# Reordering the seven block products of the second layer's down-projection and reworking the last block's output sums

A Trainium2 kernel in Tile, reviewed for correctness before it was run.

## The reference

~~~python
import jax, jax.numpy as jnp
from jax import lax
import numpy as np
D_MODEL = 1024
BATCH = 1
SEQ = 512
DEPTH = 2
GRID_W = 64
CTX_LEN = 256
FOUR_GROUPS = 4
FOUR_GC = D_MODEL // 8
FOUR_WIDTH = FOUR_GROUPS * FOUR_GC
NA_HEADS = 8
NA_HEAD_DIM = D_MODEL // 16
NA_WIDTH = NA_HEADS * NA_HEAD_DIM
NA_WIN_ROWS = 8
NA_WIN_COLS = 16
POOL_SIZES = (2, 4, 8, 16)
POOL_GC = D_MODEL // len(POOL_SIZES)
MLP_HIDDEN = 4 * D_MODEL
N_MOD = 6
RMS_EPS = 1e-6
N_EVEN = (DEPTH + 1) // 2
N_ODD = DEPTH // 2
kernel_name = "hybrid_fnet_natten_pool_dit_block"
def rms_norm(x, g):
    xf = x.astype(jnp.float32)
    y = xf * lax.rsqrt(jnp.mean(xf * xf, axis=-1, keepdims=True) + RMS_EPS)
    return (y * g.astype(jnp.float32)).astype(x.dtype)
def modulate(xn, shift, scale):
    return xn * (1.0 + scale) + shift
def sq_relu_mlp(u, w1, w2):
    a = jnp.maximum(u @ w1, 0.0)
    return (a * a) @ w2
def fourier_mix(f, w_four):
    B, N, _ = f.shape
    fg = f.reshape(B, N, FOUR_GROUPS, FOUR_GC).transpose(0, 2, 1, 3)
    mixed = jnp.fft.fft2(fg.astype(jnp.float32), norm="ortho").real.astype(f.dtype)
    out = jnp.einsum('bgnc,gcd->bngd', mixed, w_four)
    return out.reshape(B, N, FOUR_WIDTH)
def neighbourhood_attention(q, k, v, k_ctx, v_ctx, rpb):
    B, N, H, dh = q.shape
    rows = N // GRID_W
    wr = min(NA_WIN_ROWS, rows)
    def to_grid(a):
        return a.reshape(B, rows, GRID_W, H, dh).transpose(0, 3, 1, 2, 4)
    qg, kg, vg = to_grid(q), to_grid(k), to_grid(v)
    r = jnp.arange(rows)
    row_start = jnp.clip(r - wr // 2, 0, rows - wr)
    row_idx = row_start[:, None] + jnp.arange(wr)[None, :]
    kb = kg[:, :, row_idx]
    vb = vg[:, :, row_idx]
    cidx = jnp.arange(GRID_W)
    col_start = jnp.clip(cidx - NA_WIN_COLS // 2, 0, GRID_W - NA_WIN_COLS)
    col_mask = (cidx[None, :] >= col_start[:, None]) & (cidx[None, :] < col_start[:, None] + NA_WIN_COLS)
    dr = row_idx - r[:, None] + (NA_WIN_ROWS - 1)
    dc = jnp.clip(cidx[None, :] - cidx[:, None] + (NA_WIN_COLS - 1), 0, 2 * NA_WIN_COLS - 2)
    bias = rpb[:, dr[:, None, :, None], dc[None, :, None, :]]
    scale = dh ** -0.5
    s_win = jnp.einsum('bhrqd,bhrjkd->bhrqjk', qg, kb).astype(jnp.float32) * scale + bias.astype(jnp.float32)
    s_win = jnp.where(col_mask[:, None, :], s_win, -jnp.inf)
    s_win = s_win.reshape(B, H, rows, GRID_W, wr * GRID_W)
    s_ctx = jnp.einsum('bhrqd,blhd->bhrql', qg, k_ctx).astype(jnp.float32) * scale
    p = jax.nn.softmax(jnp.concatenate([s_win, s_ctx], axis=-1), axis=-1)
    p_win = p[..., :wr * GRID_W].reshape(B, H, rows, GRID_W, wr, GRID_W).astype(v.dtype)
    p_ctx = p[..., wr * GRID_W:].astype(v.dtype)
    o = jnp.einsum('bhrqjk,bhrjkd->bhrqd', p_win, vb) + jnp.einsum('bhrql,blhd->bhrqd', p_ctx, v_ctx)
    return o.transpose(0, 2, 3, 1, 4).reshape(B, N, H * dh)
def context_attention(qc, kc, vc):
    B, L, H, dh = qc.shape
    s = jnp.einsum('blhd,bmhd->bhlm', qc, kc).astype(jnp.float32) * (dh ** -0.5)
    p = jax.nn.softmax(s, axis=-1).astype(vc.dtype)
    return jnp.einsum('bhlm,bmhd->blhd', p, vc).reshape(B, L, H * dh)
def split_heads(a):
    return a.reshape(a.shape[0], a.shape[1], NA_HEADS, NA_HEAD_DIM)
def even_mixer(u, uc, w_in, w_four, q_g, k_g, rpb, w_out, update_ctx):
    p = u @ w_in
    f, q, k, v = jnp.split(p, [FOUR_WIDTH, FOUR_WIDTH + NA_WIDTH, FOUR_WIDTH + 2 * NA_WIDTH], axis=-1)
    q = rms_norm(split_heads(q), q_g)
    k = rms_norm(split_heads(k), k_g)
    v = split_heads(v)
    kvc = uc @ w_in[:, FOUR_WIDTH + NA_WIDTH:]
    kc, vc = jnp.split(kvc, [NA_WIDTH], axis=-1)
    kc = rms_norm(split_heads(kc), k_g)
    vc = split_heads(vc)
    o_four = fourier_mix(f, w_four)
    o_na = neighbourhood_attention(q, k, v, kc, vc, rpb)
    y = jnp.concatenate([o_four, o_na], axis=-1) @ w_out
    if not update_ctx:
        return y, None
    fc, qc = jnp.split(uc @ w_in[:, :FOUR_WIDTH + NA_WIDTH], [FOUR_WIDTH], axis=-1)
    qc = rms_norm(split_heads(qc), q_g)
    yc = jnp.concatenate([fourier_mix(fc, w_four), context_attention(qc, kc, vc)], axis=-1) @ w_out
    return y, yc
def multiscale_pool(u):
    N = u.shape[1]
    uf = u.astype(jnp.float32)
    zeros = jnp.zeros((uf.shape[0], 1, uf.shape[2]), jnp.float32)
    cs = jnp.concatenate([zeros, jnp.cumsum(uf, axis=1)], axis=1)
    t = jnp.arange(N)
    outs = []
    for gi, w in enumerate(POOL_SIZES):
        sl = slice(gi * POOL_GC, (gi + 1) * POOL_GC)
        lo = jnp.clip(t - w // 2, 0, N)
        hi = jnp.clip(t + w - w // 2, 0, N)
        csg = cs[..., sl]
        s = jnp.take(csg, hi, axis=1) - jnp.take(csg, lo, axis=1)
        cnt = (hi - lo).astype(jnp.float32)[None, :, None]
        outs.append(s / cnt - uf[..., sl])
    return jnp.concatenate(outs, axis=-1).astype(u.dtype)
def pool_mixer(u, w_pool, pool_scale):
    B, N, _ = u.shape
    pooled = multiscale_pool(u).reshape(B, N, len(POOL_SIZES), POOL_GC)
    y = jnp.einsum('bngc,gcd->bngd', pooled, w_pool).reshape(B, N, D_MODEL)
    return y * pool_scale
def setup_inputs(seed: int = 0) -> dict:
    key = jax.random.key(seed)
    ks = jax.random.split(key, 20)
    f32 = jnp.float32
    n = lambda k, s: jax.random.normal(k, s, f32)
    return {
        "x": n(ks[0], (BATCH, SEQ, D_MODEL)),
        "c": n(ks[1], (BATCH, D_MODEL)),
        "ctx": n(ks[2], (BATCH, CTX_LEN, D_MODEL)),
        "c_ctx": n(ks[3], (D_MODEL,)),
        "w_mod": n(ks[4], (DEPTH, D_MODEL, N_MOD * D_MODEL)) * D_MODEL ** -0.5,
        "b_mod": n(ks[5], (DEPTH, N_MOD * D_MODEL)) * 0.02,
        "norm1_g": 1.0 + 0.02 * n(ks[6], (DEPTH, D_MODEL)),
        "norm2_g": 1.0 + 0.02 * n(ks[7], (DEPTH, D_MODEL)),
        "w_in_even": n(ks[8], (N_EVEN, D_MODEL, FOUR_WIDTH + 3 * NA_WIDTH)) * D_MODEL ** -0.5,
        "w_four": n(ks[9], (N_EVEN, FOUR_GROUPS, FOUR_GC, FOUR_GC)) * FOUR_GC ** -0.5,
        "q_norm_g": 1.0 + 0.02 * n(ks[10], (N_EVEN, NA_HEAD_DIM)),
        "k_norm_g": 1.0 + 0.02 * n(ks[11], (N_EVEN, NA_HEAD_DIM)),
        "rpb": 0.1 * n(ks[12], (N_EVEN, NA_HEADS, 2 * NA_WIN_ROWS - 1, 2 * NA_WIN_COLS - 1)),
        "w_out_even": n(ks[13], (N_EVEN, FOUR_WIDTH + NA_WIDTH, D_MODEL)) * (FOUR_WIDTH + NA_WIDTH) ** -0.5,
        "w_pool": n(ks[14], (N_ODD, len(POOL_SIZES), POOL_GC, POOL_GC)) * POOL_GC ** -0.5,
        "pool_scale": 1.0 + 0.1 * n(ks[15], (N_ODD, D_MODEL)),
        "w_mlp1": n(ks[16], (DEPTH, D_MODEL, MLP_HIDDEN)) * D_MODEL ** -0.5,
        "w_mlp2": n(ks[17], (DEPTH, MLP_HIDDEN, D_MODEL)) * MLP_HIDDEN ** -0.5,
    }
def reference(x, c, ctx, c_ctx, w_mod, b_mod, norm1_g, norm2_g, w_in_even, w_four, q_norm_g, k_norm_g,
              rpb, w_out_even, w_pool, pool_scale, w_mlp1, w_mlp2):
    h, hc = x, ctx
    sc = jax.nn.silu(c)
    scc = jax.nn.silu(c_ctx)
    for l in range(DEPTH):
        update_ctx = any(j % 2 == 0 for j in range(l + 1, DEPTH))
        need_ctx_in = (l % 2 == 0) or update_ctx
        mod = (sc @ w_mod[l] + b_mod[l])[:, None, :]
        sh1, sc1, g1, sh2, sc2, g2 = jnp.split(mod, N_MOD, axis=-1)
        u = modulate(rms_norm(h, norm1_g[l]), sh1, sc1)
        if need_ctx_in:
            mod_c = scc @ w_mod[l] + b_mod[l]
            csh1, csc1, cg1, csh2, csc2, cg2 = jnp.split(mod_c, N_MOD, axis=-1)
            uc = modulate(rms_norm(hc, norm1_g[l]), csh1, csc1)
        if l % 2 == 0:
            e = l // 2
            y, yc = even_mixer(u, uc, w_in_even[e], w_four[e], q_norm_g[e], k_norm_g[e], rpb[e],
                               w_out_even[e], update_ctx)
        else:
            o = l // 2
            y = pool_mixer(u, w_pool[o], pool_scale[o])
            yc = pool_mixer(uc, w_pool[o], pool_scale[o]) if update_ctx else None
        h = h + g1 * y
        h = h + g2 * sq_relu_mlp(modulate(rms_norm(h, norm2_g[l]), sh2, sc2), w_mlp1[l], w_mlp2[l])
        if update_ctx:
            hc = hc + cg1 * yc
            hc = hc + cg2 * sq_relu_mlp(modulate(rms_norm(hc, norm2_g[l]), csh2, csc2), w_mlp1[l], w_mlp2[l])
    return h
_drawn_inputs = setup_inputs
def setup_inputs(seed=0):
    import zlib
    import numpy as np
    out = dict(_drawn_inputs(seed))
    spreads = {}
    factors = {'norm1_g': 6.137, 'norm2_g': 2.75, 'q_norm_g': 8.0, 'k_norm_g': 8.0, 'rpb': 8.0}
    for name, (base, spread) in spreads.items():
        noise = np.random.default_rng([zlib.crc32(name.encode()), seed]).standard_normal(out[name].shape)
        drawn = base * np.exp(spread * noise) if base else spread * noise
        out[name] = __import__('jax').numpy.asarray(drawn.astype(out[name].dtype))
    for name, factor in factors.items():
        out[name] = (out[name] * factor).astype(out[name].dtype)
    return out
~~~

## The kernel before

This version passed the check below.

Parts that the change does not touch are left out, as marked.

~~~python
from contextlib import ExitStack
import numpy as np
import concourse.bass as bass
import concourse.tile as tile
from concourse import mybir
from concourse._compat import with_exitstack
F32 = mybir.dt.float32
F32R = mybir.dt.float32r
AF = mybir.ActivationFunctionType
ALU = mybir.AluOpType
AX = mybir.AxisListType
PSUM = bass.MemoryType.PSUM
DRAM = bass.MemoryType.DRAM
P = 128
D = 1024
KT = D // P
N = 512
L = 256
H = 8
HALF = 256
EPS = 1e-6
NEG = -1.0e30
C_ID = 0
C_ONE = 128
C_MASK = 256
C_W = 400
BANDS = [(0, 0, 120), (112, 120, 232), (224, 232, 344), (336, 344, 456), (384, 456, 512)]
BAND_W = 288
@with_exitstack
def body(ctx: ExitStack, tc: tile.TileContext, x, c, cx, c_ctx, w_mod, b_mod, norm1_g, norm2_g,
# ... lines 31 to 33 left out
    cp = ctx.enter_context(tc.tile_pool(name="cp", bufs=1))
    tp = ctx.enter_context(tc.tile_pool(name="tp", bufs=4))
    pp = ctx.enter_context(tc.tile_pool(name="pp", bufs=1, space=PSUM))
    dp = ctx.enter_context(tc.tile_pool(name="dp", bufs=1, space=DRAM))
    PB = {"s": 3, "t": 2, "m": 3}
# ... lines 39 to 42 left out
    def small(s, w):
        return cp.tile([P, w], F32, tag=nm("c" + s), name=nm(s))
    def tmp(s, w, bufs=4):
        return tp.tile([P, w], F32, tag=f"{s}{w}", name=nm(s), bufs=bufs)
    def bank(tag, s):
        return pp.tile([P, 512], F32, tag=tag, name=nm(s), bufs=PB[tag])
    class Slots:
        def __init__(self, stack, name, sizes):
            self.p = stack.enter_context(tc.tile_pool(name=name, bufs=1))
            self.sizes = sizes
        def __call__(self, tag, s, dt=F32, shape=(P, 512)):
            return self.p.tile(list(shape), dt, tag=tag, name=nm(s), bufs=self.sizes[tag])
# ... lines 55 to 68 left out
    def split(src, hi, lo, eng=None):
        nc.scalar.copy(hi, src)
        (eng or nc.vector).tensor_tensor(lo, src, hi.bitcast(F32), op=ALU.subtract)
    def mm3(ps, lh, ll, rh, rl, start, stop):
        nc.tensor.matmul(ps, lh, rh, start=start, stop=False)
# ... lines 74 to 76 left out
    hp = ctx.enter_context(tc.tile_pool(name="hp", bufs=1))
    HT = hp.tile([P, KT, N], F32, name="h")
# ... lines 79 to 81 left out
    class Feed:
        def __init__(self, nr):
# ... lines 84 to 86 left out
            self.wait = {"w": [], "m": []}
            self.last, self.gap = 0.0, 2.5
            self.halves, self.ready = [], {}
            self.fin = None
# ... lines 91 to 106 left out
        def load(self, n=None):
            while self.loaded < len(self.items) and (n is None or n > 0):
                it = self.items[self.loaded]
                role = it[6] if it[0] == "w" else None
# ... lines 111 to 135 left out
                self.loaded += 1
                if n is not None:
                    n -= 1
        def one(self, kind, auto=True, eng=None):
            if not self.wait[kind]:
                return False
            it = self.wait[kind][0]
            _, key, _, shape, raw, _ = it[0:6]
            if kind == "w":
# ... lines 145 to 156 left out
                def low():
                    (eng or nc.vector).tensor_tensor(lo, raw, hi.bitcast(F32), op=ALU.subtract)
                    if id(it) in self.chain:
                        after = self.chain.pop(id(it))
# ... lines 161 to 172 left out
            else:
# ... lines 174 to 176 left out
                if auto:
                    self.load()
            return True
        def lows(self):
            while self.due:
                self.due.pop(0)[1]()
        def beat(self):
            self.lows()
            for kind in ("w", "m"):
                if not (self.hold and kind == "w") and self.wait[kind] and pe[0] - self.wait[kind][0][5] > 4.0:
                    if kind == "w":
                        self.one("w", eng=self.eng)
                    elif self.wait["m"][0][1][2] == 0 and self.fin:
                        pass
                    elif pe[0] - self.last > (min(self.gap, 2.0) if self.wait["m"][0][1][0:2] == (0, 5) and self.gap < 100 else self.gap):
                        self.one("m")
                        self.last = pe[0]
        def get(self, key):
            while self.lag and key not in self.seen:
# ... lines 196 to 213 left out
        def mac(self, key, w):
            l, v, k = key
            if k == 0:
                if self.fin:
                    self.finish()
                self.acc = tp.tile([P, D], F32, tag="macc", name=nm("macc"), bufs=1)
# ... lines 220 to 225 left out
        def finish(self):
# ... lines 227 to 230 left out
            for g in range(4):
                nc.tensor.matmul(ps[32 * g:32 * g + 32, 0:256], ones[:, 0:32], self.acc[:, 256 * g:256 * g + 256],
                                 start=True, stop=True, tile_position=(0, 32 * g))
            ms = tp.tile([P, 256], F32, tag="ms", name=nm("ms"), bufs=2)
            nc.vector.tensor_copy(ms, ps[:, 0:256])
            later(lambda: self.columns(l, v, ms), 7.0 if l or v == 5 else 1.5)
        def row(self, l, v):
            pss = [bank("t", "pmv") for _ in range(2)]
            for ps, hf in zip(pss, range(2)):
                nc.tensor.matmul(ps, ones, self.acc[:, 512 * hf:512 * hf + 512], start=True, stop=True)
            r = tp.tile([P, D], F32, tag="macc", name=nm("mrow"), bufs=1)
            nc.sync.dma_start(r, b_mod[l:l + 1, D * v:D * (v + 1)].to_broadcast([P, D]))
# ... lines 243 to 261 left out
    W = Feed(5)
    W.pool(ctx, "wx", 5)
    O = Slots(ctx, "ox", {"o": 10})
    mix = ctx.enter_context(ExitStack())
    A = Slots(mix, "ax", {"a": 22})
    ph1 = mix.enter_context(ExitStack())
    B = Slots(ph1, "bx", {"b": 27, "ft": 1})
# ... lines 269 to 301 left out
    kc = cp.tile([P, C_W], F32, name="kc")
# ... lines 303 to 352 left out
    def nat_squares(tiles):
        n = len(tiles)
        ss = tp.tile([P, 2, n], F32, tag=f"ssn{n}", name=nm("ssn"), bufs=1)
# ... lines 356 to 388 left out
    md = [cp.tile([P, 2, 2, 2], F32, name=f"md{j}") for j in range(4)]
# ... lines 390 to 395 left out
    def mod_out(ps):
        ms = tp.tile([P, 256], F32, tag="ms", name=nm("ms"), bufs=2)
# ... lines 398 to 423 left out
    def make_u(k):
# ... lines 425 to 427 left out
        nc.vector.tensor_scalar(to_tiles(u), from_grid(nt[k]), sc, sh, op0=ALU.mult, op1=ALU.add)
        nc.vector.tensor_tensor(ul[k], u, uh[k].bitcast(F32), op=ALU.subtract)
    def u_mm(ps, piece, k, t):
        hi, lo = piece
# ... lines 432 to 454 left out
    def step(j, between=None):
        kp = W.get(("k", j))
        if j == 0:
            for a, b in ((uh, 0), (ul, 0), (uh, 1)):
                for t in range(4):
                    nc.tensor.matmul(kps[t], a[0][:, t * P:(t + 1) * P], kp[b][:, 0, :], start=(a is uh and b == 0),
                                     stop=False)
        else:
# ... lines 463 to 531 left out
    def stacked(ps, r, t):
# ... lines 533 to 535 left out
        for a in range(2):
            s = O("o", "ks", F32R, (P, 4, 2, 64))
            src = heads(kn)[:, 4 * a:4 * a + 4, :]
            nc.scalar.copy(s[:, :, 0, :], src)
            nc.gpsimd.tensor_tensor(s[:, :, 1, :], src, s[:, :, 0, :].bitcast(F32), op=ALU.subtract)
            res.append(s)
        return res
# ... lines 543 to 586 left out
    def uc_b(k2):
        ucl[k2] = B("b", "ucl", F32R, (P, 2, L))
        nc.vector.tensor_tensor(ucl[k2], ucs[k2], uch[k2].bitcast(F32), op=ALU.subtract)
    V = [A("a", "V") for _ in range(4)]
    def context(i):
# ... lines 592 to 629 left out
    dtab = dp.tile([8, 16, 15, 48], F32, name="dtab")
# ... lines 631 to 662 left out
    def channel_tables():
        for dst, e in ((ag, 0), (bg, 1)):
            ps = bank("s", "pab")
            nc.tensor.matmul(ps, ftab[5][:, e * P:(e + 1) * P], w4, start=True, stop=True)
            if e:
                nc.vector.tensor_copy(dst, ps)
# ... lines 669 to 671 left out
    def fold(g, ps):
# ... lines 673 to 677 left out
        nc.vector.tensor_copy(fe[:, 0:257:256], f[:, 0:257:256])
        nc.vector.tensor_tensor(fo[:, 1:256], f[:, 1:256], f[:, 511:256:-1], op=ALU.subtract)
        later(lambda: channels(g, fe, fo), 3.5)
    def channels(g, fe, fo):
        pe_, po = bank("s", "pfe"), bank("s", "pfo")
        for s in range(3):
            nc.tensor.matmul(pe_[:, s * P:(s + 1) * P], fe[:, s * P:(s + 1) * P], ag[:, g * P:(g + 1) * P], start=True, stop=True)
        for s in range(2):
            nc.tensor.matmul(po[:, s * P:(s + 1) * P], fo[:, s * P:(s + 1) * P], bg[:, g * P:(g + 1) * P], start=True, stop=True)
        fa, fs = B("b", "fa"), B("b", "fs")
        nc.scalar.copy(fa[:, 0:384], pe_[:, 0:384])
        nc.scalar.copy(fs[:, 0:256], po[:, 0:256])
        later(lambda: positions(g, fa, fs), 2.0)
    def positions(g, fa, fs):
# ... lines 692 to 697 left out
        nc.scalar.copy(os_[:, 0:257], pO[:, 0:257])
        nc.vector.tensor_tensor(xo[:, 0:257], pE[:, 0:257], os_[:, 0:257], op=ALU.subtract)
        nc.vector.tensor_tensor(xo[:, 511:256:-1], pE[:, 1:256], os_[:, 1:256], op=ALU.add)
        xoh[g], xol[g] = O("o", "xoh", F32R), O("o", "xol", F32R)
# ... lines 702 to 752 left out
    WIN = [(0, 256), (0, 384), (128, 512), (256, 512)]
# ... lines 754 to 803 left out
    C = Slots(mix, "cx", {"q": 6, "qd": 1, "tb": 1, "t1": 2, "t2": 2, "pw": 6, "pc": 3, "pt": 6, "pu": 6, "ov": 1})
# ... lines 805 to 820 left out
    def q_low(h, ps):
        ql[h] = C("q", "ql", F32R)
        nc.vector.scalar_tensor_tensor(ql[h], ps, qk, qh[h].bitcast(F32), op0=ALU.mult, op1=ALU.subtract)
    def score_mm(ps, h, i, keys):
        qs = slice(i * P, (i + 1) * P)
        nc.tensor.matmul(ps, qh[h][:, qs], keys, start=True, stop=False)
        nc.tensor.matmul(ps, ql[h][:, qs], keys, start=False, stop=True)
        pe[0] += 2 * ps.shape[-1] / 2400.0
    def scores(h, a, what):
# ... lines 830 to 901 left out
    def sums(p):
        pr = bank("t", "prl")
        for i in range(4):
            for hd in range(2):
                nc.tensor.matmul(pr[64 * hd:64 * hd + 64, i * P:(i + 1) * P],
                                 st[2 * p + hd][2][:, i:i + 1].to_broadcast([P, 64]), ident, start=True, stop=True,
                                 tile_position=(0, 64 * hd))
        return pr
    def finish(p, pr):
# ... lines 911 to 918 left out
        def fourth():
            nc.vector.tensor_tensor(grid(aol[p]), o.rearrange("p (i r c) -> p r i c", i=4, r=8), grid(aoh[p]).bitcast(F32),
                                    op=ALU.subtract)
        nc.scalar.copy(o, pr)
        return [second, third, fourth]
# ... lines 924 to 941 left out
    plan = ["o . . ooo . o o",
# ... lines 943 to 949 left out
            "p pn n n . n ."]
    W.slow, W.eng = True, nc.gpsimd
    for s in range(H + 1):
        f = plan[s].split()
# ... lines 954 to 1000 left out
    M = Slots(ctx, "my", {"v": 12, "a": 6, "x": 3})
    W.pool(ctx, "wy", 3)
    tail = ctx.enter_context(ExitStack())
    Y = Slots(tail, "mz", {"v": 4, "y": 6, "z": 4, "bd": 1})
    W.gap = 1e9
    W.hold = True
    def slot_a(s, dt=F32R):
        turn_a.append(turn_a.pop(0))
        return (O("o", s, dt) if turn_a[-1] else M("a", s, dt))
    turn_a = [1, 0, 1, 1, 0, 1, 0, 1, 1, 0, 1, 0, 1, 1, 0, 1]
    turn_v = [0, 0, 0, 1]
    def slot_v(s, dt=F32R):
        turn_v.append(turn_v.pop(0))
        return (Y if turn_v[-1] else M)("v", s, dt)
    class Norm:
        def __init__(self, c0, l, v, hi, lo, own=(1, 3, 5, 6, 7), tags="y"):
            self.own, self.tags = own, tags
            self.c0, self.l, self.v, self.hi, self.lo = c0, l, v, hi, lo
            self.acc, self.sq, self.late = {}, None, []
            self.k = 0
        def add(self, d, eng=None):
            src = hT[d][:, self.c0:self.c0 + HALF]
            self.sum_up(eng)
            self.sq = Y("y", "sq", shape=(P, HALF))
            nc.scalar.activation(self.sq, src, AF.Square)
        def sum_up(self, eng=None):
            eng = eng or nc.vector
            if self.sq is not None:
                if eng in self.acc:
                    eng.tensor_tensor(self.acc[eng], self.acc[eng], self.sq, op=ALU.add)
                else:
                    self.acc[eng] = self.sq
                self.sq = None
        def sums(self):
            parts = [*self.acc.values(), self.sq]
            ps = bank("t", "pss")
            for j in range(2):
                for t in parts:
                    nc.tensor.matmul(ps[:, j:j + 1], t[:, j * P:(j + 1) * P], ones[:, 0:1], start=(t is parts[0]),
                                     stop=(t is parts[-1]))
            self.r = rstd_cols(ps[:, 0:2], 2, D)
        def spread(self):
            self.pr = rows(self.r, 2)
        def tile(self, n=1):
            for _ in range(n):
                k = self.k
                if k == KT:
                    break
                self.k += 1
                W.need(self.l, self.v)
                W.need(self.l, self.v - 1)
                scale, shift = mv[self.l, self.v], mv[self.l, self.v - 1]
                cs = slice(self.c0, self.c0 + HALF)
                t = Y(self.tags[k % len(self.tags)], "t", shape=(P, HALF))
                nc.vector.scalar_tensor_tensor(t, hT[k][:, cs], scale[:, k:k + 1], self.pr[:, 0:HALF],
                                               op0=ALU.mult, op1=ALU.mult)
                nc.scalar.activation(self.hi[k][:, cs], t, AF.Identity, bias=shift[:, k:k + 1])
                u = None
                if k not in self.own:
                    u = t
                    nc.gpsimd.tensor_tensor(u, t, self.hi[k][:, cs].bitcast(F32), op=ALU.subtract)
                self.late.append((k, t, u))
                self.low(k - 2)
            if self.k == KT:
                self.low(KT)
        def low(self, last):
            cs = slice(self.c0, self.c0 + HALF)
            while self.late and self.late[0][0] <= last:
                k, t, u = self.late.pop(0)
                shift = mv[self.l, self.v - 1][:, k:k + 1]
                if u is None:
                    nc.vector.scalar_tensor_tensor(self.lo[k][:, cs], t, shift, self.hi[k][:, cs].bitcast(F32),
                                                   op0=ALU.add, op1=ALU.subtract)
                else:
                    nc.scalar.activation(self.lo[k][:, cs], u, AF.Identity, bias=shift)
        def step(self, d):
            if d == 0:
                self.sums()
            elif d == 1:
                self.spread()
                self.tile()
            elif d > 1:
                self.tile(2)
    def half_pieces(hf):
        return (0, HALF) if hf == 0 else (HALF, N)
    def new_norm(l, v, hf, pair, **kw):
        return Norm(hf * HALF, l, v, *pair, **kw)
    def w1_items(l):
        w1v = w1[l].rearrange("(k p) n -> p k n", p=P)
        w2v = w2[l].rearrange("(c k p) n -> c p k n", p=P, k=KT)
        for c4 in range(4):
            for q in range(4):
                for e in range(2):
                    c0 = half_columns(c4, q) if l else c4 * 1024 + q * 256
                    yield ("w1", l, c4, q, e), w1v[:, 4 * e:4 * e + 4, c0:c0 + 256], 4, 256, None
            if l:
                yield from block_items(l, c4)
                continue
            for q in range(4):
                for e in range(2):
                    yield ("w2", l, c4, q, e), w2v[c4, :, 4 * e:4 * e + 4, q * 256:(q + 1) * 256], 4, 256, None
    def half_columns(c4, q):
        return 2048 * (q % 2) + 512 * c4 + 256 * (q // 2)
    PRODUCTS = ("11", "T3", "T1", "T2", "21", "22", "T4")
    def block_items(l, c4):
        def src(a, b, q):
            r0 = 2048 * a + 512 * c4 + 256 * q
            return w2[l, r0:r0 + 256, 512 * b:512 * b + 512].rearrange("(k p) n -> p k n", p=P)
        for name in PRODUCTS:
            for q in range(2):
                key = ("w2", l, c4, name, q)
                if name in ("11", "21", "22"):
                    yield key, src(int(name[0]) - 1, int(name[1]) - 1, q), 2, 512, None
                else:
                    parts, role = {"T1": (((0, 0), (0, 1)), (("a", q), True)), "T2": (((1, 1),), (("a", q), True)),
                                   "T4": (((1, 0),), (("a", q), False)),
                                   "T3": (((0, 1), (1, 1)), (("c", q), False))}[name]
                    yield key, [src(a, b, q) for a, b in parts], 2, 512, role
    mods = m0 + m1
    for l in range(2):
        for i, (key, src, a, b, role) in enumerate(w1_items(l)):
            W.w(key, src, a, b, role)
            if l or i >= 2:
                some(mods, 2 if l == 0 and i in (2, 3, 5, 8) else 1)
        if l == 0:
            wpv = w_pool[0].rearrange("g (k p) n -> p (g k) n", p=P)
            for g2 in range(2):
                W.w(("wp", g2), wpv[:, 4 * g2:4 * g2 + 4, :], 4, 256)
    W.load()
    bd = Y("bd", "bd", shape=(P, 4 * BAND_W))
    nc.sync.dma_start(bd, kband)
    pair = ([slot_v("vh") for _ in range(KT)], [slot_v("vl") for _ in range(KT)])
    nA, nB = new_norm(0, 4, 0, pair, tags="yz"), new_norm(0, 4, 1, pair, tags="yz")
    for hf, own, other in ((0, nA, None), (1, nB, nA)):
        c0, c1 = half_pieces(hf)
        for d in range(KT):
            if hf == 0 and d < len(early):
                ps = early[d]
                out_mm(ps, 1, d, (3,), (aoh, aol), c0, c1)
            else:
                ps = bank("m", "pwo")
                out_mm(ps, 1, d, range(4), (aoh, aol), c0, c1)
            if hf and d % 4 == 3:
                for q in range(2):
                    W.done(("o", 1, d // 4, q))
            add_h(d, ps, mv[0, 2], c0, c1)
            own.add(d, hf and d % 3 == 2 and nc.gpsimd)
            if other:
                other.step(d - 1)
            if hf == 0:
                if d in (1, 3, 5):
                    W.one("w", eng=nc.gpsimd)
                elif d in (2, 6):
                    W.one("m")
                tick()
            elif d == 7:
                W.one("w", eng=nc.gpsimd)
    def act(ps, slot):
        a, a2 = M("x", "a"), M("x", "a2")
        th, tl = slot("ah"), slot("al")
        nc.scalar.activation(a, ps, AF.Relu)
        nc.scalar.activation(th, a, AF.Square)
        nc.vector.tensor_tensor(a2, a, a, op=ALU.mult)
        nc.vector.tensor_tensor(tl, a2, th.bitcast(F32), op=ALU.subtract)
        return th, tl
    def mlp(l, v, slot, nB, tile_done, half_done, between=None):
        vh, vl = v
        waiting = []
        def w1_mm(ps, c4, q, m, c0, c1, ks=range(KT)):
            for k in ks:
                hi, lo = W.get(("w1", l, c4, q, k // 4))
                mm3(ps[:, c0:c1], hi[:, k % 4, m * P:(m + 1) * P], lo[:, k % 4, m * P:(m + 1) * P],
                    vh[k][:, c0:c1], vl[k][:, c0:c1], k == 0, k == KT - 1)
                if k % 2 and k < 6 and c1 == N:
                    tick()
        def w2_mm(ps, c4, q, m, ah, c0, c1):
            for k in range(KT):
                hi, lo = W.get(("w2", l, c4, q, k // 4))
                mm3(ps[:, 0:c1 - c0], hi[:, k % 4, m * P:(m + 1) * P], lo[:, k % 4, m * P:(m + 1) * P],
                    ah[k][0][:, c0:c1], ah[k][1][:, c0:c1], k == 0, k == KT - 1)
                if k % 2 and k < 6:
                    tick()
        def free(name, c4, q):
            for e in range(2):
                W.done((name, l, c4, q, e))
        for c4 in range(4):
            ah = []
            first = 0
            if c4 == 0:
                pss = [bank(tg, "pw1") for tg in ("m", "m", "m", "s")]
                for hf in range(2):
                    c0, c1 = half_pieces(hf)
                    if hf == 0:
                        for ks in (range(6), range(6, KT)):
                            for i in range(2):
                                w1_mm(pss[i], c4, 0, i, c0, c1, ks)
                                if between:
                                    between.pop(0)()
                            if ks[0] == 0 and l == 0:
                                nB.sums()
                        if l:
                            nB.sums()
                        w1_mm(pss[2], c4, 1, 0, c0, c1, range(2 * l))
                        nB.spread()
                        nB.tile(2)
                        w1_mm(pss[2], c4, 1, 0, c0, c1, range(2 * l, KT))
                        nB.tile(3)
                        w1_mm(pss[3], c4, 1, 1, c0, c1)
                        nB.tile(3)
# ... lines 1210 to 1271 left out
    def z_tile(b, between={}, late=None):
        t0 = BANDS[b][0]
        z = Y("z", "z", shape=(P, D))
        for g2 in range(2):
# ... lines 1276 to 1284 left out
            def evict(g2=g2, ps=ps):
                nc.scalar.copy(z[:, 512 * g2:512 * g2 + 512], ps)
            if g2 and late is not None:
                late.append(evict)
            else:
                evict()
        return z
    def band(zs, bs, d, tag="m"):
# ... lines 1293 to 1295 left out
        for b in bs:
            o0, o1 = BANDS[b][1:]
            at = 288 * g + {0: 0, 4: 232}.get(b, 120)
            nc.tensor.matmul(ps[:, o0 - first:o1 - first], zs[b][:, d * P:(d + 1) * P], bd[:, at:at + o1 - o0],
                             start=True, stop=True)
            pe[0] += 0.22
        return lambda: add_h(d, ps, gate, first, BANDS[bs[-1]][2])
# ... lines 1303 to 1309 left out
    uB.tile(2)
    late[0]()
    uB.tile(KT)
# ... lines 1313 to 1330 left out
    nA.tile(2)
    late[0]()
    for g2 in range(2):
        W.done(("wp", g2))
    last = [band(zs, (3, 4), d, "sst"[d]) for d in range(3)]
    nA.tile(KT)
    added = []
    def add_b(n):
        for _ in range(n):
            d = len(added)
            added.append(d)
            last[d]()
            nB.add(d, d % 3 == 2 and nc.gpsimd)
    def rest(n):
        last.extend([band(zs, (3, 4), len(last) + i, "s") for i in range(n)])
        add_b(n)
    add_b(3)
    W.hold = False
    W.one("w", eng=nc.gpsimd)
    def mlp_blocks(l, v, nB, between):
        vh, vl = v
        A11, S3, A12, A22, S1, S2, S4 = range(7)
        left = {"11": A11, "T3": S3, "21": A12, "T1": S1, "T2": S2, "T4": A22, "22": S4}
        def w1_mm(ps, c4, q, m, c0, c1, ks=range(KT)):
            for k in ks:
# ... lines 1356 to 1369 left out
        def sums(q):
            jj = q // 2
            if q % 2 == 0:
                parts("11", jj)
                tt(S3, A11, S3, ALU.subtract, jj)
                parts("T3", jj)
            else:
                tt(S2, A22, S3, ALU.add, jj)
                tt(S1, S2, A11, ALU.subtract, jj)
                parts("T1", jj)
                tt(S4, S2, A12, ALU.subtract, jj)
        def parts(name, jj):
            hi, lo = M("v", "sh", F32R), M("v", "sl", F32R)
            split(two(left[name], jj), hi, lo)
            sp.setdefault(name, {})[jj] = (hi, lo)
        def product(name, pss, cont, i_first=True, last=None):
            order = ([(i, j) for i in range(2) for j in range(4)] if i_first else
                     [(i, j) for jj in range(2) for i in range(2) for j in (2 * jj, 2 * jj + 1)])
            for i, j in order:
# ... lines 1389 to 1392 left out
                rh, rl = hi[:, j % 2, :], lo[:, j % 2, :]
                go = j > 0 or cont
                nc.tensor.matmul(ps, lh, rh, start=not go, stop=False, skip_group_check=cont)
                nc.tensor.matmul(ps, lh, rl, start=False, stop=False, skip_group_check=cont)
                nc.tensor.matmul(ps, ll, rh, start=False, stop=j == 3, skip_group_check=cont)
                pe[0] += 3 * 512 / 2400.0
                if j % 2:
                    tick()
                if last and j == 3:
                    last(i)
            sp.pop(name)
            for q in range(2):
                W.done(("w2", l, c4, name, q))
        def free(name, c4, q):
            for e in range(2):
                W.done((name, l, c4, q, e))
        def into(acc, i, ps, op=ALU.add, fresh=False):
            if fresh:
                nc.scalar.copy(acc[:, i, :], ps)
            elif op == ALU.subtract:
                nc.vector.tensor_tensor(acc[:, i, :], acc[:, i, :], ps, op=op)
            else:
                nc.vector.tensor_tensor(acc[:, i, :], ps, acc[:, i, :], op=op)
        def store(acc, i, t, b):
            nc.sync.dma_start(out[0, t * P:(t + 1) * P, 512 * b:512 * b + 512], acc[:, i, :])
        def stream(t, b):
            return HT[:, 4 * b:4 * b + 4, t * P:(t + 1) * P]
        def turn(k):
            ps = bank("t", "pht")
            for t in range(4):
                nc.tensor.transpose(ps[:, t * P:(t + 1) * P], hT[k][:, t * P:(t + 1) * P], ident)
            nc.scalar.copy(hT[k], ps)
        def base(a, i, t, b, op):
            acc, g = ac[a][:, i, :], mv[l, 5][:, 512 * b:512 * b + 512]
            if a:
                nc.vector.tensor_tensor(acc, ac[1][:, i, :], acc, op=ALU.add)
            nc.vector.tensor_tensor(acc, acc, g, op=ALU.mult)
            wide = acc.rearrange("p (k n) -> p k n", k=4)
            nc.vector.tensor_tensor(wide, stream(t, b), wide, op=op)
        for c4 in range(4):
            sp = {}
            final = c4 == 3
            if c4 == 0:
                pss = [bank(tg, "pw1") for tg in ("m", "m", "m", "s")]
                for hf in range(2):
                    c0, c1 = half_pieces(hf)
                    if hf == 0:
                        for ks in (range(6), range(6, KT)):
                            for i in range(2):
                                w1_mm(pss[i], c4, 0, i, c0, c1, ks)
                                if between:
                                    between.pop(0)()
                        nB.sums()
                        w1_mm(pss[2], c4, 1, 0, c0, c1, range(2))
                        nB.spread()
                        nB.tile(2)
                        w1_mm(pss[2], c4, 1, 0, c0, c1, range(2, KT))
                        nB.tile(3)
                        w1_mm(pss[3], c4, 1, 1, c0, c1)
                        nB.tile(3)
                        tail.close()
                        W.behind = True
                        G = Slots(ctx, "mg", {"e": 1, "acc": 5})
                        E = G("e", "E", shape=(P, 7, 4, 256))
                        ac = [G("acc", "acc", shape=(P, 2, 512)) for _ in range(5)]
                        continue
                    for i in range(4):
                        w1_mm(pss[i], c4, i // 2, i % 2, c0, c1)
                        act(pss[i], i // 2, i % 2)
                        if i % 2:
                            free("w1", c4, i // 2)
                            sums(i // 2)
                        tick()
                        W.gap, W.hold = 3.8, False
                        for k in (2 * i, 2 * i + 1):
                            turn(k)
            done = 2 if c4 == 0 else 0
            for q in range(4):
                if q >= done:
                    for m in range(2):
                        ps = bank("m", "pw1")
                        w1_mm(ps, c4, q, m, 0, N)
                        act(ps, q, m)
                        if m:
                            free("w1", c4, q)
                        tick()
                    sums(q)
                if final and q == 0:
                    W.need(l, 5)
                    for a, t, b, op in ((0, 0, 0, ALU.add), (3, 2, 1, ALU.subtract), (2, 2, 0, ALU.add), (4, 0, 1, ALU.subtract)):
                        for i in range(2):
                            later(lambda a=a, i=i, t=t, b=b, op=op: base(a, i, t + i, b, op))
            flush()
            def banks(tags):
                return [bank(t, "pw2") for t in tags]
            g0, g1 = (mv[l, 5][:, 0:512], mv[l, 5][:, 512:D]) if final else (None, None)
            xs = {}
            def more(name):
                for jj in range(2):
                    parts(name, jj)
            def gated(a, i, src, g, op):
                y = M("x", "y")
                nc.vector.tensor_tensor(y, src, g, op=ALU.mult)
                nc.vector.tensor_tensor(ac[a][:, i, :], ac[a][:, i, :], y, op=op)
            A = banks("mm")
            product("11", A, False, last=lambda i: into(ac[1], i, A[i], fresh=c4 in (0, 3)))
            parts("T2", 0)
            C = banks("ss")
            product("T3", C, False, last=None if final else lambda i: into(ac[3], i, C[i], fresh=c4 == 0))
            parts("T2", 1)
            Dk = banks("ms")
            product("T1", Dk, False, last=None if final else lambda i: into(ac[3], i, Dk[i]))
            more("21")
            B = banks("tt")
            product("T2", B, False, last=lambda i: into(ac[1], i, B[i], ALU.subtract))
            more("22")
            if final:
                for i in range(2):
                    xs[i] = M("x", "xc")
                    nc.vector.tensor_tensor(xs[i], Dk[i], ac[1][:, i, :], op=ALU.add)
                for i in range(2):
                    nc.vector.tensor_tensor(xs[i], C[i], xs[i], op=ALU.add)
            def sum_a(i):
                if final:
                    gated(0, i, A[i], g0, ALU.add)
                    store(ac[0], i, i, 0)
                else:
                    into(ac[0], i, A[i], fresh=c4 == 0)
            product("21", A, True, last=sum_a)
            more("T4")
            if final:
                for i in range(2):
                    gated(3, i, xs[i], g1, ALU.subtract)
                    store(ac[3], i, 2 + i, 1)
            def sum_e(i):
                if final:
                    y = M("x", "y")
                    nc.vector.tensor_tensor(y, Dk[i], ac[1][:, i, :], op=ALU.add)
                    gated(4, i, y, g1, ALU.subtract)
                    store(ac[4], i, i, 1)
                else:
                    into(ac[4], i, Dk[i], fresh=c4 == 0)
            if final:
                for i in range(2):
                    gated(2, i, ac[1][:, i, :], g0, ALU.add)
            product("22", Dk, True, last=sum_e)
            def sum_f(i):
                if final:
                    gated(2, i, C[i], g0, ALU.add)
                    store(ac[2], i, 2 + i, 0)
                else:
                    into(ac[2], i, C[i], fresh=c4 == 0)
            product("T4", C, True, last=sum_f)
    mlp_blocks(1, pair, nB, [lambda n=n: rest(n) for n in (3, 2, 0, 0)])
def _constants():
    kc = np.zeros((P, C_W), np.float64)
    kc[:, C_ID:C_ID + P] = np.eye(P)
    kc[:, C_ONE:C_ONE + P] = 1.0
    cl = np.arange(P) % 16
    for var, i in enumerate((0, 1, 3)):
        q = 16 * i + cl
        start = np.clip(q - 8, 0, 48)
        key = 16 * (i - 1) + np.arange(48)
        ok = (key[None, :] >= start[:, None]) & (key[None, :] < start[:, None] + 16)
        kc[:, C_MASK + 48 * var:C_MASK + 48 * var + 48] = np.where(ok, 0.0, NEG)
    kf = np.zeros((6, P, 257), np.float64)
    k = np.arange(257)
    for s in range(2):
        n = np.arange(P) + P * s
        ang = 2 * np.pi * ((n[:, None] * k[None, :]) % N) / N
        kf[s] = np.cos(ang) / 256
        kf[3 + s] = np.sin(ang) / 256
    kf[2, 0] = np.where(k % 2, -1.0, 1.0) / 256
    m = np.arange(P)
    ang = 2 * np.pi * ((m[:, None] * m[None, :]) % P) / P
    kf[5, :, 0:P] = np.cos(ang)
    kf[5, :, P:2 * P] = np.sin(ang)
    t = np.arange(N)
    kb = np.zeros((P, 4, BAND_W), np.float64)
    for g, w in enumerate((2, 4, 8, 16)):
        lo, hi = np.clip(t - w // 2, 0, N), np.clip(t + w - w // 2, 0, N)
        i = t[:, None]
        full = ((i >= lo) & (i < hi)) / (hi - lo) - (i == t)
        for (t0, o0, o1), at in ((BANDS[0], 0), (BANDS[1], 120), (BANDS[4], 232)):
            kb[:, g, at:at + o1 - o0] = full[t0:t0 + P, o0:o1]
    return {"kconst": kc.astype(np.float32), "kfour": kf.astype(np.float32),
            "kband": kb.reshape(P, 4 * BAND_W).astype(np.float32)}
_INS = ["x", "c", "ctx", "c_ctx", "w_mod", "b_mod", "norm1_g", "norm2_g", "w_in_even", "w_four", "q_norm_g",
        "k_norm_g", "rpb", "w_out_even", "w_pool", "pool_scale", "w_mlp1", "w_mlp2"]
def kernel(**inputs):
    import concourse.bacc as bacc
    from concourse.bass_utils import run_bass_kernel_spmd
    nc = bacc.Bacc("TRN2", target_bir_lowering=False, num_devices=1, dynamic_dma_scratch_size=2048)
    arrays = {f"in_{n}": np.ascontiguousarray(inputs[n]) for n in _INS}
    arrays.update(_constants())
    args = [nc.dram_tensor(n, a.shape, mybir.dt.from_np(a.dtype), kind="ExternalInput").ap()
            for n, a in arrays.items()]
    args.append(nc.dram_tensor("out", (1, N, D), F32, kind="ExternalOutput").ap())
    with tile.TileContext(nc) as tc:
        body(tc, *args)
    r = run_bass_kernel_spmd(nc, [arrays], core_ids=[0])
    return r.results[0]["out"]
~~~

## The change

The last MLP's second matmul is done per hidden chunk as seven Strassen-Winograd block products. The change moves the "22" and "T4" products ahead of "21", in both the weight feed order and the compute order. In the last chunk, three of the four output blocks can then be gated and stored while matmuls still run, and only the simplest block, `A`, is left for the end. The gating reuses the temporaries that hold the sums, so fewer scratch tiles are needed.

~~~diff
--- before.py
+++ after.py
@@ -1100,9 +1100,9 @@
                 for e in range(2):
                     yield ("w2", l, c4, q, e), w2v[c4, :, 4 * e:4 * e + 4, q * 256:(q + 1) * 256], 4, 256, None
     def half_columns(c4, q):
         return 2048 * (q % 2) + 512 * c4 + 256 * (q // 2)
-    PRODUCTS = ("11", "T3", "T1", "T2", "21", "22", "T4")
+    PRODUCTS = ("11", "T3", "T1", "T2", "22", "T4", "21")
     def block_items(l, c4):
         def src(a, b, q):
             r0 = 2048 * a + 512 * c4 + 256 * q
             return w2[l, r0:r0 + 256, 512 * b:512 * b + 512].rearrange("(k p) n -> p k n", p=P)
@@ -1489,10 +1489,10 @@
             xs = {}
             def more(name):
                 for jj in range(2):
                     parts(name, jj)
-            def gated(a, i, src, g, op):
-                y = M("x", "y")
+            def gated(a, i, src, g, op, y=None):
+                y = M("x", "y") if y is None else y
                 nc.vector.tensor_tensor(y, src, g, op=ALU.mult)
                 nc.vector.tensor_tensor(ac[a][:, i, :], ac[a][:, i, :], y, op=op)
             A = banks("mm")
             product("11", A, False, last=lambda i: into(ac[1], i, A[i], fresh=c4 in (0, 3)))
@@ -1501,49 +1501,48 @@
             product("T3", C, False, last=None if final else lambda i: into(ac[3], i, C[i], fresh=c4 == 0))
             parts("T2", 1)
             Dk = banks("ms")
             product("T1", Dk, False, last=None if final else lambda i: into(ac[3], i, Dk[i]))
-            more("21")
+            more("22")
             B = banks("tt")
             product("T2", B, False, last=lambda i: into(ac[1], i, B[i], ALU.subtract))
-            more("22")
+            more("T4")
             if final:
                 for i in range(2):
                     xs[i] = M("x", "xc")
                     nc.vector.tensor_tensor(xs[i], Dk[i], ac[1][:, i, :], op=ALU.add)
                 for i in range(2):
                     nc.vector.tensor_tensor(xs[i], C[i], xs[i], op=ALU.add)
+            def sum_e(i):
+                if final:
+                    y = M("x", "y")
+                    nc.vector.tensor_tensor(y, Dk[i], ac[1][:, i, :], op=ALU.add)
+                    gated(4, i, y, g1, ALU.subtract, y)
+                    store(ac[4], i, i, 1)
+                else:
+                    into(ac[4], i, Dk[i], fresh=c4 == 0)
+            product("22", Dk, True, last=sum_e)
+            more("21")
+            if final:
+                for i in range(2):
+                    gated(3, i, xs[i], g1, ALU.subtract, xs[i])
+                    store(ac[3], i, 2 + i, 1)
+            def sum_f(i):
+                if final:
+                    y = M("x", "y")
+                    nc.vector.tensor_tensor(y, C[i], ac[1][:, i, :], op=ALU.add)
+                    gated(2, i, y, g0, ALU.add, y)
+                    store(ac[2], i, 2 + i, 0)
+                else:
+                    into(ac[2], i, C[i], fresh=c4 == 0)
+            product("T4", C, True, last=sum_f)
             def sum_a(i):
                 if final:
                     gated(0, i, A[i], g0, ALU.add)
                     store(ac[0], i, i, 0)
                 else:
                     into(ac[0], i, A[i], fresh=c4 == 0)
             product("21", A, True, last=sum_a)
-            more("T4")
-            if final:
-                for i in range(2):
-                    gated(3, i, xs[i], g1, ALU.subtract)
-                    store(ac[3], i, 2 + i, 1)
-            def sum_e(i):
-                if final:
-                    y = M("x", "y")
-                    nc.vector.tensor_tensor(y, Dk[i], ac[1][:, i, :], op=ALU.add)
-                    gated(4, i, y, g1, ALU.subtract)
-                    store(ac[4], i, i, 1)
-                else:
-                    into(ac[4], i, Dk[i], fresh=c4 == 0)
-            if final:
-                for i in range(2):
-                    gated(2, i, ac[1][:, i, :], g0, ALU.add)
-            product("22", Dk, True, last=sum_e)
-            def sum_f(i):
-                if final:
-                    gated(2, i, C[i], g0, ALU.add)
-                    store(ac[2], i, 2 + i, 0)
-                else:
-                    into(ac[2], i, C[i], fresh=c4 == 0)
-            product("T4", C, True, last=sum_f)
     mlp_blocks(1, pair, nB, [lambda n=n: rest(n) for n in (3, 2, 0, 0)])
 def _constants():
     kc = np.zeros((P, C_W), np.float64)
     kc[:, C_ID:C_ID + P] = np.eye(P)
~~~

## The check

The check is the build for the chip, then a run in the instruction-level simulator with its race detector on. The run must end, and the outputs must be finite and agree with the reference within bounds. The ways it can end:

A. it passes
B. a data race: two accesses to the same memory (SBUF, PSUM or DRAM) that nothing orders, a PSUM bank conflict among them
C. a semaphore race: a wait that different increments can meet, or an increment or clear that is not ordered with a wait and can change what the wait sees
D. deadlock or hang: instructions wait on each other for ever, whether the build finds the cycle, the simulator stops, or the run times out
E. NaN or inf turns up in an output or on the way
F. wrong values: finite, but they differ from the reference by more than the check allows
G. a read of memory that was never written or still holds another tile's data, or an access out of bounds
H. the build refuses the kernel: no space, an operand or instruction that the hardware rules do not allow, or a check of the builder such as low-precision accumulation
I. the chip stops the program with an error

## The review, before the run

**Feed order against use order.** `PRODUCTS` now reads 11, T3, T1, T2, 22, T4, 21. The `product(...)` calls appear in exactly that order, so pieces are still loaded, split and released first-in first-out. Each product still releases its two keys with `W.done(("w2", l, c4, name, q))`. The mod items keep their positions, because the number of items is unchanged.

**Weight chain T1 → T2 → T4 (role `("a", q)`).** The relative order is unchanged. The distance from T2 to T4 falls from six weight items to four, while T1 to T2 already works at distance two. The held raw tiles are freed sooner. If each held or loaded item takes one of five raw tiles, T2 q0/q1, 22 q0/q1 and T4 q0 just fit. Much of `Feed.load` and `Feed.one` is not shown, so this place deserves the least trust.

**PSUM banks.** `A`=mm, `C`=ss, `Dk`=ms and `B`=tt occupy all 3+3+2 banks, as before.
- `Dk` holds the T1 product and then takes 22. For chunks 0 to 2, `into(ac[3], i, Dk[i])` is written before that. In the last chunk, the `xs` sums read `Dk` and `C` in code placed before `product("22", Dk, True...)` and `product("T4", C, True...)`. Tile turns these into write-after-read waits, so PE may stall but cannot overwrite early.
- `A` now stays open until the end. Its only earlier reader is `into(ac[1], i, A[i], ...)`, before "21" adds to it.
- Nothing else starts a group in these banks, so `start=not go` with `cont` accumulates onto set bits.
- The next chunk's first `bank("m", "pw1")` can take the slot of `Dk[0]`. The following ones wait for `sum_a`, which needs nothing from the next chunk, so there is no cycle.

**`M("v")`, 12 slots, four per product.** 11, T3 and T1 fill 12. T2 enters as 11 and T3 leave. 22 follows T1. `more("T4")` makes T2+22+T4 = 12 at most, and `more("21")` reuses T2's slots. Each new allocation waits only on an earlier product. The counts match the old order with names exchanged.

**`M("x")`, 3 slots, last chunk.** `xs[0]` and `xs[1]` hold two, and `y` in `sum_e(0)` takes the third. `sum_e(1)` waits for that `y` to be released by earlier Vector work. `gated(3, i, xs[i], g1, ALU.subtract, xs[i])` needs no new slot and frees both `xs`, and the `sum_f` and `sum_a` tiles follow. No holder waits on a later tile.

**`E`.** `parts("21")` reads A12 later than before, but still ahead of the next chunk's `act` in program order. All sums into `E` are finished in `sums(3)`.

**Algebra.** At the end of T2, `ac[1]` = P11 − P_T2 for this chunk. The earlier chunks' part went into blocks 2, 3 and 4 through `base`, traced before `flush()`.
- Block 4 subtracts (T1+22+ac1)·g1, as before.
- Block 3 subtracts (T1+T3+ac1)·g1, using `xs` taken before 22 and T4 are added.
- Block 2 formerly added ac1·g0 and C·g0 separately. It now adds (C+ac1)·g0, which differs only in rounding.
- Block 0 is unchanged.

Each of the four output quadrants is stored once per `i`, after its final update.

**Operand rules.** `tensor_tensor(y, C[i], ac[1][:, i, :])` has one PSUM input and one SBUF input. The PSUM skill page states that a second PSUM input would read as zeros, and no instruction here has one. In-place `y = y * g` overlaps exactly, element on element, as `base` already does. Shapes are [128, 512] fp32 throughout.

**Closures.** `sum_e`, `sum_f` and `sum_a` are called inside `product` in the same trip, so `c4`, `final` and the bank lists are current. `y=None` keeps the old path for block 0.

**Ticks.** Every product advances `pe[0]` and ticks equally, so deferred mod work falls at the same points. `W.need(l, 5)` still precedes the use of `g0` and `g1`.

Chances: A 91, B 1, C 0.5, D 3, E 0.5, F 2, G 0.5, H 1, I 0.5.

Forecast: A

## The result

The version passed the check.

## An earlier try

An earlier version of this change deadlocked:

~~~text
DeadlockException: Deadlock detected!
Tile y_1924_9151 (needed by I-9152, InstTensorTensor from kernel.py::1495) is waiting for a slot of tag 'x' of pool 'my' (bufs=3); all of that tag's slots are held by xc_1921_9131, xc_1922_9133, y_1923_9149.
If the tiles on a line above must be live at the same time, raise bufs= for their tag or give some of them another tag.
  line 1590, in kernel: with tile.TileContext(nc) as tc:
~~~

From that version to this one:

~~~diff
--- before.py
+++ after.py
@@ -1484,20 +1484,20 @@
                             later(lambda a=a, i=i, t=t, b=b, op=op: base(a, i, t + i, b, op))
             flush()
             def banks(tags):
                 return [bank(t, "pw2") for t in tags]
             g0, g1 = (mv[l, 5][:, 0:512], mv[l, 5][:, 512:D]) if final else (None, None)
             xs = {}
             def more(name):
                 for jj in range(2):
                     parts(name, jj)
-            def gated(a, i, src, g, op):
-                y = M("x", "y")
+            def gated(a, i, src, g, op, y=None):
+                y = M("x", "y") if y is None else y
                 nc.vector.tensor_tensor(y, src, g, op=ALU.mult)
                 nc.vector.tensor_tensor(ac[a][:, i, :], ac[a][:, i, :], y, op=op)
             A = banks("mm")
             product("11", A, False, last=lambda i: into(ac[1], i, A[i], fresh=c4 in (0, 3)))
             parts("T2", 0)
             C = banks("ss")
             product("T3", C, False, last=None if final else lambda i: into(ac[3], i, C[i], fresh=c4 == 0))
             parts("T2", 1)
             Dk = banks("ms")
@@ -1510,33 +1510,33 @@
                 for i in range(2):
                     xs[i] = M("x", "xc")
                     nc.vector.tensor_tensor(xs[i], Dk[i], ac[1][:, i, :], op=ALU.add)
                 for i in range(2):
                     nc.vector.tensor_tensor(xs[i], C[i], xs[i], op=ALU.add)
             def sum_e(i):
                 if final:
                     y = M("x", "y")
                     nc.vector.tensor_tensor(y, Dk[i], ac[1][:, i, :], op=ALU.add)
-                    gated(4, i, y, g1, ALU.subtract)
+                    gated(4, i, y, g1, ALU.subtract, y)
                     store(ac[4], i, i, 1)
                 else:
                     into(ac[4], i, Dk[i], fresh=c4 == 0)
             product("22", Dk, True, last=sum_e)
             more("21")
             if final:
                 for i in range(2):
-                    gated(3, i, xs[i], g1, ALU.subtract)
+                    gated(3, i, xs[i], g1, ALU.subtract, xs[i])
                     store(ac[3], i, 2 + i, 1)
             def sum_f(i):
                 if final:
                     y = M("x", "y")
                     nc.vector.tensor_tensor(y, C[i], ac[1][:, i, :], op=ALU.add)
-                    gated(2, i, y, g0, ALU.add)
+                    gated(2, i, y, g0, ALU.add, y)
                     store(ac[2], i, 2 + i, 0)
                 else:
                     into(ac[2], i, C[i], fresh=c4 == 0)
             product("T4", C, True, last=sum_f)
             def sum_a(i):
                 if final:
                     gated(0, i, A[i], g0, ALU.add)
                     store(ac[0], i, i, 0)
                 else:
~~~

## Which parts matter

Each of these was run through the same check:

- the change without its part at lines 1104 to 1104 (from `PRODUCTS = ("11", "T3", "T1", "T2", "21", "22", "T4")`) of the kernel before: passed the check

## Why

**A place without a spare slot is tag `x` of `M`, with three slots.** In the last chunk, the loop `xs[i] = M("x", "xc")` takes two slots. Both tiles are read last by `gated(3, i, xs[i], g1, ALU.subtract, xs[i])`, which stands after `product("22", Dk, True, last=sum_e)`. In code order, only one slot is therefore left while `sum_e` runs.
- `sum_e(0)` puts its `y` there. `gated(4, i, y, g1, ALU.subtract, y)` multiplies that tile in place and subtracts it from `ac[4]`, so no fourth tile is needed.
- `sum_e(1)` needs a slot again. It waits for the `y` of `sum_e(0)`, whose last reader, the subtract into `ac[4]`, is earlier in the code. Nothing that releases the slot stands behind the waiter.
- `gated(3, ...)` then ends both `xs` tiles, and `sum_f` and `sum_a` have room.

**The earlier try decides this point.** It had the same product order, but `gated` always made its own tile. Its report names the waiter `y_1924_9151` and the holders `xc_1921_9131`, `xc_1922_9133` and `y_1923_9149`.
- In code order the two `xc` tiles come first, then the `y` of `sum_e(0)`, then the `y` inside its `gated`, which is the waiter.
- The waiter's own instruction reads `y_1923`, so that holder cannot go first. The two `xc` holders are released only by the `gated(3, ...)` calls, which follow the waiter in the code and write `x` tiles of their own. No slot could come free.

The try and the present version differ only in the `y` argument of `gated` and its three uses. By the count, the use in `sum_e` alone would be enough. With it, `gated(3, ...)` and `sum_f` would each still find a slot for a separate tile. Each use on its own was not run.

In the old order, `xs` was held across `product("21", ...)`. There `sum_a` took only one `x` tile at a time, so three slots sufficed. Moving "22" into that span brought in a function that took two.

**Feed order.** The run without the change to `PRODUCTS` passed. The pieces were then fed as 21, 22, T4 and used as 22, T4, 21. Matching orders are therefore not needed for this check. How `W.get` copes with the mismatch lies in lines left out, and any effect on time was not run.

**PSUM contents.** `xs` must hold T1 + T3 + `ac[1]`. The adds from `Dk[i]` and `C[i]` stand before the products that add 22 and T4 to those banks, so Tile makes the later matmuls wait. Taking `xs` after `product("22", ...)` would put 22 into block 3 (not run). `A` is now open longer, but nothing else starts a group in its banks. `start=not go` is false when `cont` is set, so 21 adds to 11.

**Sums.** Block 2 is now (`C` + `ac[1]`)·`g0`, added once. Before, `ac[1]`·`g0` and `C`·`g0` were added separately. The two are equal apart from rounding, and the comparison passed. The `base` calls that use the older `ac[1]` are written out at the latest by `flush()`, before `into(ac[1], ...)` overwrites it with `fresh`.

**`M("v")`.** Twelve slots hold at most three products of four tiles: T2, 22 and T4 at `more("T4")`, then 22, T4 and 21. Each new tile waits only on a product earlier in the code.

## On a chip

No run shown was on a chip, and no timing is shown, so whether the new order saves time is open. The in-place steps on `y` depend on the waits Tile puts between consecutive Vector instructions: the Trainium skill's page "VectorE: DVE Perf Modes" reports that the pipeline flush alone does not make such a read-after-write safe on trn2.

## The review in hindsight

The forecast was right. The deciding step was the count of `M("x")`: two slots for `xs`, the third for the `y` of `sum_e(0)`, and "`sum_e(1)` waits for that `y` to be released by earlier Vector work". The earlier try deadlocked on this tag one tile sooner, at the tile that `gated` made inside `sum_e(0)`.

The review gave the least trust to the weight feed, much of which is not shown, and opened with the matching of `PRODUCTS` to the call order. The run with the old feed order also passed, so that match is not what the result rests on. In code order the `x` tag had no slot to spare during `sum_e`. The review did not say that the `y` passed to `gated` there is what keeps a fourth tile from being needed. It did say that `gated(3, ...)` needs no new slot.

## What to carry to other kernels

When calls are reordered, list for each slot tag the tiles that stay live across every moved call, and add the most tiles that call and its helpers hold at once, including a helper's own scratch tile. A helper that writes a new tile while its source sits in the same tag needs two slots. If every other slot is then held by a tile that is released only further down the code, the build may find a deadlock. Writing in place over the source, element on element and where no one needs it afterwards, removes one of the two.
